# A change to a kernel

A Trainium2 kernel in Tile. Each change is traced through the code before it is run; then its result is given, and at the end why.

## The inputs

From the reference program:

~~~python
D_MODEL = 2048
BATCH = 1
SEQ = 512
DEPTH = 1
CHUNK = 64
HEAD_DIM = 128
N_HEADS_SB = 8
N_HEADS_FOX = 8
W_SB = N_HEADS_SB * HEAD_DIM
W_FOX = N_HEADS_FOX * HEAD_DIM
MIX_WIDTH = W_SB + W_FOX
IN_COLS = 3 * W_SB + 3 * W_FOX + N_HEADS_FOX
D_FF = 4 * D_MODEL
Q_BLOCK = 128
EPS = 1e-6
kernel_name = "hybrid_stickbreaking_fox_block"
_drawn_inputs = setup_inputs
def setup_inputs(seed: int = 0) -> dict:
    key = jax.random.key(seed)
    ks = jax.random.split(key, 12)
    f32 = jnp.float32
    x = jax.random.normal(ks[0], (BATCH, SEQ, D_MODEL), f32)
    g_attn = 1.0 + 0.05 * jax.random.normal(ks[1], (DEPTH, D_MODEL), f32)
    w_in = jax.random.normal(ks[2], (DEPTH, D_MODEL, IN_COLS), f32) * D_MODEL ** -0.5
    b_f = jax.random.uniform(ks[3], (DEPTH, N_HEADS_FOX), f32, 1.0, 4.0)
    g_out_sb = 1.0 + 0.05 * jax.random.normal(ks[4], (DEPTH, W_SB), f32)
    g_out_fox = 1.0 + 0.05 * jax.random.normal(ks[5], (DEPTH, W_FOX), f32)
    w_out = jax.random.normal(ks[6], (DEPTH, MIX_WIDTH, D_MODEL), f32) * MIX_WIDTH ** -0.5
    g_mlp = 1.0 + 0.05 * jax.random.normal(ks[7], (DEPTH, D_MODEL), f32)
    w_up = jax.random.normal(ks[8], (DEPTH, D_MODEL, D_FF), f32) * D_MODEL ** -0.5
    w_down = jax.random.normal(ks[9], (DEPTH, D_FF, D_MODEL), f32) * D_FF ** -0.5
    g_final = 1.0 + 0.05 * jax.random.normal(ks[10], (D_MODEL,), f32)
    return {"x": x, "g_attn": g_attn, "w_in": w_in, "b_f": b_f,
            "g_out_sb": g_out_sb, "g_out_fox": g_out_fox, "w_out": w_out,
            "g_mlp": g_mlp, "w_up": w_up, "w_down": w_down, "g_final": g_final}
def setup_inputs(seed=0):
    import zlib
    import numpy as np
    out = dict(_drawn_inputs(seed))
    spreads = {}
    factors = {}
    for name, (base, spread) in spreads.items():
        noise = np.random.default_rng([zlib.crc32(name.encode()), seed]).standard_normal(out[name].shape)
        drawn = base * np.exp(spread * noise) if base else spread * noise
        out[name] = __import__('jax').numpy.asarray(drawn.astype(out[name].dtype))
    for name, factor in factors.items():
        out[name] = (out[name] * factor).astype(out[name].dtype)
    return out
~~~

## The kernel

This version passes the check below. Parts that the changes do not touch are left out, as marked.

~~~python
from contextlib import ExitStack
import concourse.bass as bass
import concourse.tile as tile
from concourse import mybir
from concourse._compat import with_exitstack
from concourse.masks import make_identity
F32 = mybir.dt.float32
F32R = mybir.dt.float32r
AF = mybir.ActivationFunctionType
ALU = mybir.AluOpType
PSUM = bass.MemoryType.PSUM
P = 128
NT = 512
TB = NT // P
D = 2048
KC = D // P
NH = 8
# ... lines 18 to 23 left out
NU = DFF // P // 2
# ... lines 25 to 28 left out
def block_kernel(ctx, tc, x, g_attn, w_in, b_f, g_out_sb, g_out_fox, w_out, g_mlp, w_up, w_down, g_final, y):
    nc = tc.nc
    pe, act, dve, pool, sp = nc.tensor, nc.scalar, nc.vector, nc.gpsimd, nc.sync
# ... lines 32 to 34 left out
    cp = ctx.enter_context(tc.tile_pool(name="const", bufs=1))
    wp = ctx.enter_context(tc.tile_pool(name="w", bufs=3))
# ... lines 37 to 40 left out
    dp = ctx.enter_context(tc.tile_pool(name="dp", bufs=1, space=bass.MemoryType.DRAM))
    lows, last_heads = [None], [None] * 5
    def split(hi, lo, src, scale=None):
        if scale is None:
            ins = act.copy(hi, src)
            lows[0] = dve.tensor_tensor(lo, src, hi.bitcast(F32), op=ALU.subtract)
        else:
            ins = act.mul(hi, src, scale)
# ... lines 49 to 77 left out
    ident = cp.tile([P, P], F32, name="ident")
# ... lines 79 to 84 left out
    g_up, g_sb, g_fx = g_rest[:, :KC], g_rest[:, KC:KC + NH], g_rest[:, KC + NH:]
# ... lines 86 to 89 left out
    sums = cp.tile([P, TB, 4], F32, name="ss1")
    ss1, last_sum, before_last = sums[:, :, :2], sums[:, 0, 2:3], sums[:, 1, 2:3]
    ss2 = cp.tile([P, TB, 4], F32, name="ss2")
# ... lines 93 to 98 left out
    A_ORDER = (1, 4, 5, 6, 2, 7, 3)
    ROOMS = [f"f{c}{p}" for c in "hl" for p in A_ORDER]
    EARLY = [ROOMS[i] for i in (0, 1, 2, 3, 12, 13, 6, 7)]
    form1 = ctx.enter_context(tc.tile_pool(name="form1", bufs=1, reuse_waits="tile"))
# ... lines 103 to 110 left out
    class Plan:
        def __init__(self):
            self.jobs = []
        def at(self, t, f, *args):
            self.jobs.append((t, len(self.jobs), f, args))
        def run(self):
            for _, _, f, args in sorted(self.jobs, key=lambda j: j[:2]):
                f(*args)
    class Piece:
        def __init__(self, src, a, b):
            self.src, self.a, self.b = src, a, b
# ... lines 122 to 124 left out
        def source(self):
            return self.raw
        def cast(self):
            self.hi, self.lo = (w.rearrange("p (a b) -> p a b", a=self.a) for w in hi_lo(self.a * self.b))
            act.copy(self.hi, self.source())
        def low(self):
            lows[0] = dve.tensor_tensor(self.lo, self.source(), self.hi.bitcast(F32), op=ALU.subtract)
# ... lines 132 to 147 left out
        def tile(*args, **kwargs):
            acc_turn[0] += 1
            return accs[1 - acc_turn[0] % 2].tile(*args, **kwargs)
# ... lines 151 to 163 left out
    with ExitStack() as stage:
        vf = stage.enter_context(tc.tile_pool(name="vf", bufs=1, reuse_waits="tile"))
        vq = [stage.enter_context(tc.tile_pool(name="vq0", bufs=1, side="right", reuse_waits="tile"))]
        vps = [stage.enter_context(tc.tile_pool(name=f"v{c}", bufs=1, space=PSUM, reuse_waits="tile")) for c in "xyz"]
# ... lines 168 to 181 left out
        plan = Plan()
# ... lines 183 to 207 left out
        def square_x(half, t, out=None):
            x_ = xt[half][:, :, t, :]
# ... lines 210 to 234 left out
        t0, step = 5.9, 1.93
        mm_at = {j: t0 + step * n for n, j in enumerate(seq)}
        pieces, room = {}, {}
        class Placed(Piece):
            def __init__(self, raw):
                self.raw, self.a, self.b = raw, *raw.shape[1:]
# ... lines 241 to 280 left out
        for k in range(2, K8):
# ... lines 282 to 286 left out
            cast, low = (-2.4, -1.4) if k == 2 else (-5.36, -3.91)
# ... lines 288 to 349 left out
        class Product(Piece):
            def __init__(self, p, group, a, T, first):
                self.p, self.a0, self.T, self.group = p, a, T, group
                self.a, self.b, self.first = 2, NV, first
                self.names = {1: ("11",), 2: ("21",), 3: ("22",), 5: ("11", "12", "11"), 6: ("11", "22", "11"),
                              4: ("21", "21", "11"), 7: ("12", "22", "12")}[p]
            def source(self):
                if self.p == 1 and self.group == 1:
                    return early_11[self.a0 // 4][:, self.a0 % 4:self.a0 % 4 + 2]
                return quads[self.group][self.names[0]][:, self.a0:self.a0 + 2]
            def sum(self):
                out, u, v = (quads[self.group][n][:, self.a0:self.a0 + 4] for n in self.names)
                dve.tensor_tensor(out, u, v, op=ALU.subtract)
# ... lines 363 to 368 left out
            def multiply(self):
                ps = self.T[0]
                for t in range(2):
                    ts = slice(t * P, (t + 1) * P)
                    for i in range(2):
                        k = self.a0 + i
                        lh, ll = self.left(k)
                        mm3(ps[:, t, :NV], lh[:, ts], ll[:, ts], self.hi[:, i, :], self.lo[:, i, :],
                            self.first and k == 0, k == K8 - 1)
# ... lines 378 to 390 left out
        def product(p, group, T, new=None, leads=(6.4, 4.2, 2.6)):
            t = TV + STARTS[group][p]
            if new is not None:
                plan.at(t - 0.01, new_bank, T, new)
            for n, a in enumerate(range(0, K8, 2)):
                w = Product(p, group, a, T, new is not None)
                tm = t + TP / 4 * n
                if group == 1:
                    if len(w.names) > 1 and a % 4 == 0:
                        plan.at(TV + SUMS[p][a // 4], w.sum)
                    plan.at(TV + CASTS[p][n], w.cast)
                    plan.at(TV + LOWS[p][n], w.low)
                else:
                    if len(w.names) > 1 and a % 4 == 0:
                        plan.at(tm - leads[0], w.sum)
                    plan.at(tm - leads[1], w.cast)
                    plan.at(tm - leads[2], w.low)
                plan.at(tm, w.multiply)
# ... lines 409 to 437 left out
        def added(name, T, t0, group, j):
            out = keep[name]
            for i in range(2):
                dve.scalar_tensor_tensor(out[:, i, :], T[0][:, i, :NV], r1s[0][:, t0 + i:t0 + i + 1], out[:, i, :], op0=ALU.mult, op1=ALU.add)
            sp.dma_start(vd[group][:, t0:t0 + 2, j * NV:(j + 1) * NV], out)
# ... lines 443 to 509 left out
        def open_quads():
            xr_cm.__exit__(None, None, None)
            vq.append(stage.enter_context(tc.tile_pool(name="vq1", bufs=1, side="right", reuse_waits="tile")))
# ... lines 513 to 517 left out
        for group in (1, 2):
# ... lines 519 to 521 left out
            T = {c: [None] for c in "xyz"}
# ... lines 523 to 542 left out
        for piece, load, cast, low in zip(first_pieces, (5.9, 6.0, END + 6 * TP), (21.1, 35.0, END + 7 * TP - 3.5), (22.55, 37.15, END + 7 * TP - 1.5)):
# ... lines 544 to 561 left out
    with tc.tile_pool(name="att", bufs=1, side="right", reuse_waits="tile") as at, \
            tc.tile_pool(name="attp", bufs=1, space=PSUM, reuse_waits="tile") as atp:
# ... lines 564 to 569 left out
        plan = Plan()
# ... lines 571 to 575 left out
            w = now["rw"] = at.tile([P, NT], F32, tag="uh4", name="rw")
# ... lines 577 to 621 left out
        class Head:
            def __init__(self, i):
                self.i, self.h = i, order[i]
# ... lines 625 to 684 left out
            def p_high(self):
                if self.i < 2 * NH - 1:
                    self.ph, self.pl = wide("ph", F32R), wide("pl", F32R)
                else:
                    both = at.tile([P, 2, 1280], F32R, tag="ws", name="p_last")
# ... lines 690 to 693 left out
            def product(self):
                v, hs = v_of[self.i // 2], slice(self.i % 2 * P, (self.i % 2 + 1) * P)
                if self.i == 2 * NH - 1:
                    oq = atp.tile([P, 1536], F32, tag="s", name="oq")
                    self.o, self.q = oq[:, :NT], oq[:, NT:2 * NT]
                else:
                    self.o, self.q = atp.tile([P, NT], F32, tag="o", name="o"), None
                for j in range(TB):
                    n = NT - j * P
                    js = slice(OFF_T[j], OFF_T[j] + n)
                    last_heads[0] = mm3(self.o[:, j * P:], v[0][:, j, hs], v[1][:, j, hs], self.ph[:, js], self.pl[:, js], j == 0, j == TB - 1)
# ... lines 705 to 737 left out
        class WeightSums:
            def __init__(self, m, ds, place):
                self.m, self.ds, self.place, self.n = m, ds, place, len(ds) * NT
            def load(self, sides=(0, 1)):
# ... lines 742 to 744 left out
                for s in sides:
                    src = w_out[(2 * self.m + s) * P:(2 * self.m + s + 1) * P].rearrange("p (j c) -> p j c", j=2)
                    sp.dma_start(self.b[:, 2 * s:2 * s + 2], src[:, :, self.ds[0] * NT:self.ds[0] * NT + self.n])
            def high(self, i):
                self.both = at.tile([P, 2, NT], F32R, tag="thi", name="tboth")
                act.copy(self.both[:, 0], self.q[(0, 2)[i]][:, :NT])
            def low(self, i):
                dve.tensor_tensor(self.both[:, 1], self.q[(0, 2)[i]][:, :NT], self.both[:, 0].bitcast(F32), op=ALU.subtract)
                sp.dma_start(wraws[i][:, self.m // 2, :, self.m % 2], self.both.bitcast(F32))
            def sum(self, i):
                out, u, v = ((0, 1, 0), (1, 3, 1), (3, 3, 0), (2, 2, 3))[i]
                dve.tensor_tensor(self.q[out], self.q[u], self.q[v], op=ALU.subtract)
# ... lines 757 to 759 left out
            def low_6(self):
                t2 = self.q[3][:, :NT]
# ... lines 762 to 810 left out
        TRI, TPER = 0.681, 27.05
        heads = [Head(i) for i in range(2 * NH)]
        T0 = 0.0
        begin_ = [T0 - 21.8] + [T0 + 0.0 + TPER * n for n in range(2 * NH)]
        for n in range(2 * NH + 1):
            t = TPER * n
            i_s, i_o = n - 1, n - 2
            if n < 2 * NH:
                pieces = []
                for a, (which, hf) in enumerate(((0, 0), (0, 1), (1, 0), (1, 1))):
# ... lines 821 to 823 left out
                    cast, low = ((-11.7, -6.9), (0.3, 5.4), (5.6, 10.9), (12.45, 13.95))[a]
                    load = cast - 16 if n != 2 or a else -21.4
                    if n == 1:
                        load = -23.0 if a == 0 else load
                        cast, low = ((-7.0, -5.0), (-3.0, -2.0), (2.9, 3.9), (8.5, 9.5))[a]
                    if n == 0:
                        cast, low, load = 16.3, 18.2, 0.3
# ... lines 831 to 840 left out
            else:
                pieces = []
                for a in range(4):
# ... lines 844 to 846 left out
                    cast, low = ((-11.7, -6.9), (0.3, 3.3), (9.0, 10.0), (13.0, 14.5))[a]
                    pieces.append(w.plan(plan, t + cast - 16, t + cast, t + low))
                unit = 0
# ... lines 850 to 870 left out
            if 0 <= i_o < 2 * NH - 2:
                H = heads[i_o]
                plan.at(t + 0.68, H.product)
# ... lines 874 to 878 left out
        for i, dt in ((2 * NH - 2, 1.0), (2 * NH - 1, 3.0)):
            H = heads[i]
            plan.at(t_end + dt, H.product)
# ... lines 882 to 886 left out
        for dt, f in ((16.25, widen_r1), (17.0, turn_r1), (17.5, lambda: act.copy(rb, now["rb"]))):
# ... lines 888 to 894 left out
        plan.run()
# ... lines 896 to 900 left out
    form2 = ctx.enter_context(tc.tile_pool(name="form2", bufs=1, reuse_waits="tile"))
    class form:
        @staticmethod
        def tile(*args, tag, **kwargs):
            return (form1 if tag in EARLY else form2).tile(*args, tag=tag, **kwargs)
    G_ORDER = (1, 2, 6, 5, 7, 3, 4)
    G = {p: [form.tile([P, NH, 2 * P], F32R, tag=ROOMS[2 * i + c], name=f"g{p}") for c in range(2)]
         for i, p in enumerate(G_ORDER)}
    F = {p: [None, None] for p in A_ORDER}
    def f_parts(p, a):
        t_ = F[p][a // 2 % 2]
        return [t_[:, a // 4 * 2 + a % 2, c, :] for c in range(2)]
    def f_both(p, a):
        return F[p][a // 2 % 2][:, a // 4 * 2 + a % 2].rearrange("p c n -> p (c n)")
    PAIRS = (0, 1, 4, 5, 6, 7, 2, 3)
    sm = ctx.enter_context(tc.tile_pool(name="sm", bufs=2, reuse_waits="tile"))
    xp_cm = tc.tile_pool(name="xp", bufs=1, reuse_waits="tile")
    xp = xp_cm.__enter__()
    ops, turns = ExitStack(), ExitStack()
    trp = turns.enter_context(tc.tile_pool(name="tr1", bufs=2, space=PSUM, side="right", reuse_waits="tile"))
    xd = [dp.tile([P, TB, NT], F32, name=f"xd{n}") for n in range(4)]
    def a_source(p, c, s=None):
        a11, a21, a12, a22 = (c[:, :, i, j:j + 2 * P] for i in range(2) for j in (0, 2 * P))
        s = a22 if s is None else s
        if p == 5:
            dve.tensor_tensor(s, a21, a22, op=ALU.add)
        if p == 6:
            dve.tensor_tensor(s, s, a11, op=ALU.subtract)
        if p == 7:
            dve.tensor_tensor(a21, a11, a21, op=ALU.subtract)
        if p == 3:
            dve.tensor_tensor(a12, a12, s, op=ALU.subtract)
# ... lines 933 to 938 stand in the diff
            cols = slice(2 * u * P, 2 * (u + 1) * P)
            rows_ = w_up.rearrange("(a i p) f -> i p a f", i=2, p=P)
            self.rows = rows_[0][:, :, cols], rows_[1][:, :, cols]
            self.b = []
            if u >= 2:
                self.load(0)
# ... lines 945 to 961 stand in the diff
                dve.tensor_tensor(b11, b12, b11, op=ALU.subtract)
# ... lines 963 to 972 stand in the diff
        def room(self, p):
            return [w.rearrange("p (a b) -> p a b", b=P) for w in hi_lo(2 * NT)]
        def parts(self, p):
            src = self.source(p)
            hi, lo = self.room(p)
            split(hi, lo, src)
            return hi, lo
        def multiply(self, p, parts):
            hi, lo = parts
            if self.A is None:
                self.A, self.C, self.B = (ups.tile([P, NT], F32, tag=c, name=f"ps{c}") for c in "acb")
                self.rest = self.B[:, 2 * P:]
                if not self.both:
                    self.A, self.B, self.C = (q[:, :2 * P] for q in (self.A, self.B, self.C))
            ps = {1: self.A, 6: self.A, 7: self.A, 4: self.A, 2: self.B, 5: self.C, 3: self.C}[p]
            if self.both:
                narrow_first = p in (2, 3, 4)
                for narrow in (narrow_first, not narrow_first):
                    for a in PAIRS:
                        last = a == PAIRS[-1] and narrow != narrow_first
                        if narrow:
                            ins = pe.matmul(ps[:, 2 * P:], lo[:, a, :], f_parts(p, a)[0], start=False, stop=last, skip_group_check=True)
                        else:
                            ins = pe.matmul(ps, hi[:, a, :], f_both(p, a), start=a == PAIRS[0] and p in (1, 5), stop=last, skip_group_check=True)
                return ins
            if p == 2:
                pe.matmul(self.rest, hi[:, 0, :], f_parts(p, PAIRS[0])[0], start=True, stop=True, skip_group_check=True)
# ... lines 1000 to 1009 stand in the diff
                    hidden[0] = sg[0].tile([P, 2, 2, NT], F32, tag="c", name="c", bufs=2)
                self.pair = hidden[0]
                self.c = hidden[0][:, self.u % 2]
                self.m6 = sm.tile([P, 2 * P], F32, tag="m6", name="m6l")
            if p == 2:
                self.l = sg[0].tile([P, 2, NT], F32, tag="l", name="l")
            t1, t2 = slice(0, 2 * P), slice(2 * P, NT)
            if p == 1:
                act.copy(self.B, self.A)
            at_ = {6: (1, t1), 2: (0, t1), 7: (1, t2), 4: (0, t2)}.get(p)
            if at_ is not None:
                ps = self.B if p == 2 else self.A
                act.copy(self.c[:, at_[0], at_[1]], ps[:, :2 * P])
                act.copy(self.m6 if p == 6 else self.l[:, at_[0], at_[1]], ps[:, 2 * P:])
        def sums(self, p):
            t1, t2 = slice(0, 2 * P), slice(2 * P, NT)
            if p == 7:
                for q, ps in ((self.c, self.C[:, :2 * P]), (self.l, self.C[:, 2 * P:])):
                    dve.tensor_tensor(q[:, 1, t2], q[:, 1, t2], ps, op=ALU.add)
            if p == 3:
                dve.tensor_tensor(self.c[:, 1, t1], self.c[:, 1, t1], self.C[:, :2 * P], op=ALU.add)
                dve.tensor_tensor(self.l[:, 1, t1], self.m6, self.C[:, 2 * P:], op=ALU.add)
                dve.tensor_tensor(self.c, self.c, self.l, op=ALU.add)
        def squares(self):
            act.activation(self.c, self.c, AF.Relu)
# ... lines 1035 to 1053 stand in the diff
                if p == 6:
# ... lines 1055 to 1066 stand in the diff
                act.activation(self.c, self.c, AF.Square)
    aps, bps, cps = (ops.enter_context(tc.tile_pool(name=f"{c}ps", bufs=1, space=PSUM, reuse_waits="tile")) for c in "abc")
    A, B, C = (q.tile([P, 2, NT], F32, name=f"acco{c}") for c, q in zip("abc", (aps, bps, cps)))
    A, B = (A, B), (B, A)
    S_OF = xp.tile([P, NH, 2 * P], F32, tag="hr1", name="s12")
    out_rows = w_out.rearrange("(m s p) c -> s p m c", s=2, p=P)
    def g_form(p, *parts):
        for m0, m1 in parts:
            a_form(p, mixed[:, 2 * m0:2 * m1].rearrange("p (m s) n -> p m s n", s=2), [g[:, m0:m1, :] for g in G[p]])
# ... lines 1076 to 1080 left out
    def out_piece(p, db, m0):
        hi, lo = (w.rearrange("p (a b) -> p a b", a=2) for w in hi_lo(2 * NT))
        if db == 0 and p in (1, 2):
            begun_ = [sp.dma_start(w.bitcast(F32), wraws[p - 1][:, m0 // 2, i]) for i, w in enumerate((hi, lo))][1]
        elif db == 0 and p == 6:
            begun_ = sp.dma_start(hi.bitcast(F32), whigh[:, m0 // 2])
            sp.dma_start(lo.bitcast(F32), wsums[:, m0 // 2, 3, db])
# ... lines 1088 to 1091 left out
        ps = {2: B[db], 5: C, 3: C}.get(p, A[db])
        for t in range(2):
            ts = slice(t * P, (t + 1) * P)
# ... lines 1095 to 1098 left out
    def out_weights(p, db, m0):
        raw = wp.tile([P, 2, NT], F32, tag="wraw", name="wo")
        cols = slice(db * NT, (db + 1) * NT)
        if p in (1, 2, 3):
            i, j = {1: (0, 0), 2: (1, 0), 3: (1, 1)}[p]
            begun_ = sp.dma_start(raw, out_rows[i][:, m0:m0 + 2, j * 2 * NT:(j + 1) * 2 * NT][:, :, cols])
        else:
            begun_ = sp.dma_start(raw, wsums[:, m0 // 2, {5: 0, 7: 1, 4: 2, 6: 3}[p], db])
        return raw, begun_
    units, casts = [], [None]
    first_loads = [(u, k, slice(a, a + 2)) for u in range(2) for k in range(2) for a in range(0, KC // 2, 2)]
    hr, quarter = [[None, None], [None, None]], {}
    def begin(t, j, db):
        if t + j + db == 0:
            quarter[t, j] = wp.tile([P, 2, NT], F32, tag="wraw", name="x2")
        else:
            quarter[t, j] = xp.tile([P, 2, NT], F32, tag="x2", name="x2", bufs=3)
        sp.dma_start(quarter[t, j], xq[:, 2 * t:2 * t + 2, (2 * j + db) * NT:(2 * j + db + 1) * NT])
    def take(p, db):
        q, ps = {1: ((0, 0), A[db]), 5: ((1, 1), C), 6: ((0, 1), A[db]), 2: ((0, 0), B[db]), 7: ((1, 1), A[db]),
# ... lines 1119 to 1144 stand in the diff
        a_form(p, hr[db][j], [F[p][db][:, 2 * j:2 * j + 2, c, :] for c in range(2)])
    pending = []
    for db in range(2):
        if db == 1:
            begin(0, 0, db)
        else:
            for p in (1, 2):
                g_form(p, (4, 8), (0, 2), (2, 3))
            with tc.issue_after(last_heads[2].ins):
# ... lines 1154 to 1157 left out
            with tc.issue_after(last_heads[3].ins):
                out_piece(1, 0, 6)
            with tc.issue_after(last_heads[2].ins):
                with tc.issue_after(last_heads[0].ins):
                    out_piece(1, 0, 0)
                    out_piece(2, 0, 4)
                with tc.issue_after(last_heads[1].ins):
# ... lines 1165 to 1170 left out
            last_heads[4] = lows[0]
        for i, p in enumerate(G_ORDER):
            for m0 in (2,) if db == 0 and p in (1, 2) else (4, 6, 0, 2):
                ins = out_piece(p, db, m0)
                if pending:
                    with tc.issue_after(casts[0].ins), tc.issue_after(lows[0].ins):
                        left_form(*pending.pop(0))
                if (db or p in (3, 4)) and m0 in (6, 2) and first_loads:
                    with tc.issue_after(ins.ins):
                        u, k, a = first_loads.pop(0)
                        units[u].load(k, a)
                if db == 0 and p in (6, 5, 7) and m0 == 2:
                    with tc.issue_after(ins.ins):
                        begin(*{6: (0, 1), 5: (1, 1), 7: (1, 0)}[p], db)
                if db == 0 and p in (6, 5) and m0 != 4:
                    with tc.issue_after(last_heads[4].ins):
                        g_form({6: 7, 5: 3}[p], {6: (4, 8), 0: (0, 2), 2: (2, 4)}[m0])
            if db == 0 and p == 5:
# ... lines 1189 to 1191 left out
                rw = ctx.enter_context(tc.tile_pool(name="rw", bufs=5, side="right", reuse_waits="tile"))
                units += [Unit(0), Unit(1)]
# ... lines 1194 to 1201 left out
            if len(squares) > 0:
                with ExitStack() as order_:
                    if casts[0] is not None:
                        order_.enter_context(tc.issue_after(casts[0].ins))
                    take_squares()
            if p in (2, 7, 3):
                turn_quarter(*{2: (0, 0), 7: (1, 1), 3: (0, 1)}[p], db)
            if db == 1 and p == 6:
                left_form(1, 1, 0)
            if db == 1 and p == 3:
                left_form(1, 1, 1)
                for j in range(2):
                    left_form(2, 1, j)
# ... lines 1215 to 1222 stand in the diff
    ups_cm = tc.tile_pool(name="ups", bufs=2, space=PSUM, reuse_waits="tile")
    ups = ups_cm.__enter__()
    GROUPS = [(0, 3), (3, 3)] + [(u, 4) for u in range(6, NU - 2, 4)]
    ufd, at_unit = {}, {}
    for u0, n in GROUPS:
        ufd[u0, n] = {p: dp.tile([P, 2, n, 2 * P], F32, name=f"ufd{p}_{u0}") for p in range(1, 8)}
        for j in range(n):
            at_unit[u0 + j] = (u0, n), j
    usd = [dp.tile([P, 2, 2, NT], F32, name=f"usd{u}") for u in range(2)]
    def form_steps(p, c, u):
        src = a_source(p, c)
        yield
        st = wp.tile([P, 2, 2, 2 * P], F32R, tag="wraw", name="st")
        act.copy(st[:, 0], src)
        yield
        dve.tensor_tensor(st[:, 1], src, st[:, 0].bitcast(F32), op=ALU.subtract)
        (g0, j0), (g1, j1) = (at_unit[u + i] for i in range(2))
        if g0 == g1:
            sp.dma_start(ufd[g0][p][:, :, j0:j0 + 2, :], st.bitcast(F32))
        else:
            for i, (g, j) in enumerate(((g0, j0), (g1, j1))):
                sp.dma_start(ufd[g][p][:, :, j, :], st[:, :, i, :].bitcast(F32))
    def last_steps(u, h):
        yield
        st = wp.tile([P, 2, NT], F32R, tag="wraw", name="su")
        act.copy(st[:, 0], hidden[0][:, u, h])
        yield
        dve.tensor_tensor(st[:, 1], hidden[0][:, u, h], st[:, 0].bitcast(F32), op=ALU.subtract)
        sp.dma_start(usd[u][:, :, h, :], st.bitcast(F32))
    ORDER = (1, 5, 2, 6, 3, 7, 4)
    UF_AT = dict(zip(ORDER, (1, 5, 6, 2, 7, 4, 3)))
# ... lines 1254 to 1258 left out
    def load_uf(p, group):
        uf[p] = form.tile([P, 2, group[1], 2 * P], F32R, tag=f"fh{UF_AT[p]}", name=f"uf{p}")
        sp.dma_start(uf[p].bitcast(F32), ufd[group][p])
    def load_b(group, db):
# ... lines 1263 to 1265 left out
        for s in range(2):
            for j in range(2):
                t_ = rw.tile([P, n, NT], F32, tag="rw", name="wd")
                c0 = j * 2 * NT + db * NT
                sp.dma_start(t_, rows_[s][:, :, c0:c0 + NT])
                b.append(t_)
        return b
    def multiply_down(ps, p, u0, hi, lo, first, last):
        m = hi.shape[1]
        for t in range(2):
            ts = slice(t * P, (t + 1) * P)
            for u in range(m):
                mm3(ps[:, t, :], uf[p][:, 0, u0 + u, ts], uf[p][:, 1, u0 + u, ts], hi[:, u, :], lo[:, u, :],
                    first and u == 0, last and u == m - 1)
    def down_source(p, b, u0, m):
        b11, b12, b21, b22 = (t_[:, u0:u0 + m] for t_ in b)
        if p == 5:
            dve.tensor_tensor(b11, b12, b11, op=ALU.subtract)
        if p == 6:
            dve.tensor_tensor(b11, b22, b11, op=ALU.subtract)
        if p == 4:
            dve.tensor_tensor(b21, b21, b11, op=ALU.subtract)
        if p == 7:
            dve.tensor_tensor(b12, b22, b12, op=ALU.subtract)
        return {1: b11, 2: b21, 5: b11, 6: b11, 4: b21, 7: b12, 3: b22}[p]
    def down_take(p, db, ps, first):
        if first:
            if p not in M:
                M[p] = form.tile([P, 2, 2, NT], F32, tag=f"fl{SUM_AT[p]}", name=f"m{p}")
            act.copy(M[p][:, :, db, :], ps)
        else:
            dve.tensor_tensor(M[p][:, :, db, :], M[p][:, :, db, :], ps, op=ALU.add)
    def down_room(m):
        return [w.rearrange("p (a b) -> p a b", a=m) for w in hi_lo(m * NT)]
    def second(p, b, db, n):
        src = down_source(p, b, 0, n)
        ps = M1[db] if p == 1 else dps.tile([P, 2, NT], F32, tag="dps", name="accd")
        for u0 in range(0, n, 2):
            m = min(2, n - u0)
            hi, lo = down_room(m)
            casts[0] = split(hi, lo, src[:, u0:u0 + m, :])
# ... lines 1307 to 1309 left out
    def add_residual(p, db):
        t0, j = {2: (0, 0), 3: (0, 1), 4: (1, 0), 7: (1, 1)}[p]
        r = wp.tile([P, 2, NT], F32, tag="wraw", name="xr")
        sp.dma_start(r, xd[2 * j + db][:, 2 * t0:2 * t0 + 2, :])
        yield
        for t in range(2):
            act.mul(r[:, t], r[:, t], v2[:, 2 * t0 + t:2 * t0 + t + 1])
        yield
        dve.tensor_tensor(M[p][:, :, db, :], M[p][:, :, db, :], r, op=ALU.add)
        if p == 7:
            dve.tensor_tensor(M[4][:, :, db, :], M[4][:, :, db, :], r, op=ALU.subtract)
# ... lines 1321 to 1349 stand in the diff
    ev = cp.tile([P, TB], F32, name="ev")
    dve.scalar_tensor_tensor(ev, v2, EPS, v2, op0=ALU.mult, op1=ALU.mult)
    xp_cm.__exit__(None, None, None)
    hx = ctx.enter_context(tc.tile_pool(name="hx", bufs=1, reuse_waits="tile"))
    more_parts.append(lambda: parts_at(hx, "hx"))
    sg_cm = tc.tile_pool(name="sg", bufs=1, reuse_waits="tile")
    sg.append(sg_cm.__enter__())
    turns.close()
    mps_cm = tc.tile_pool(name="mps", bufs=1, space=PSUM, side="right", reuse_waits="tile")
    mps = mps_cm.__enter__()
    M1 = [mps.tile([P, 2, NT], F32, tag="m1", name="m1_0")]
    todo += [(q, hidden[0], 0) for q in A_ORDER]
    class FirstDown:
        def source(self, i):
            return b_first[0][:, 2 * i:min(2 * i + 2, GROUPS[0][1])]
        def room(self, i):
            m = min(2, GROUPS[0][1] - 2 * i)
            return [w.rearrange("p (a b) -> p a b", a=m) for w in hi_lo(m * NT)]
        def multiply(self, i, parts):
            multiply_down(M1[0], 1, 2 * i, *parts, i == 0, i == 1)
        def copies(self, i):
            pass
        sums = copies
    made = {2: Unit(2), NU: FirstDown()}
    steps = [(u - i, p, n) for u in range(2, NU)
             for n, (i, p) in enumerate(((0, 1), (1, 4), (0, 5), (1, 3), (0, 6), (0, 2), (0, 7))) if u - i >= 2]
    steps += [(NU, 0, -1), (NU - 1, 4, -1), (NU, 1, -1), (NU - 1, 3, -1)]
    srcs, rooms = {}, {}
    def at_step(k):
        return (made[steps[k][0]], steps[k][1]) if 0 <= k < len(steps) else (None, None)
    def step_source(k):
        w, p = at_step(k)
        if w is not None and k not in srcs and k not in rooms:
            srcs[k] = w.source(p)
    def step_cast(k):
        w, p = at_step(k)
        if w is not None and k not in rooms:
            rooms[k] = w.room(p)
            act.copy(rooms[k][0], srcs[k])
    def step_low(k):
        w, p = at_step(k)
        if w is not None and k in srcs:
            hi, lo = rooms[k]
            lows[0] = dve.tensor_tensor(lo, srcs.pop(k), hi.bitcast(F32), op=ALU.subtract)
    going, later, pair_next = [], [], None
    def form_low():
        if going and going[0][1] == 2:
            next(going.pop()[0], None)
        if todo and not going:
            job = todo.pop(0)
            going.append([(form_steps if len(job) == 3 else last_steps)(*job), 1])
# ... lines 1401 to 1406 stand in the diff
        for k in range(len(steps)):
            n = steps[k][2]
            if n == 0 and steps[k][0] + 1 < NU:
                made[steps[k][0] + 1] = Unit(steps[k][0] + 1)
            if n == 0 and steps[k][0] + 1 == NU:
                for p in ORDER:
                    load_uf(p, GROUPS[0])
                b_first = load_b(GROUPS[0], 0)
            w, p = at_step(k - 1)
# ... lines 1416 to 1421 stand in the diff
            if later and next(later[0], 1):
                later.pop()
            step_low(k + 2)
            if n == 3:
                step_source(k + 5)
            step_source(k + 4)
            if w is not None:
                w.sums(p)
                if p == 3:
                    later.append(w.squares())
                    if w.u % 2 == 1 and w.u < NU - 2:
                        pair_next = w
# ... lines 1434 to 1440 stand in the diff
                w.multiply(p, rooms.pop(k))
    w, p = at_step(len(steps) - 1)
    w.finish(p)
    ups_cm.__exit__(None, None, None)
    mps2_cm = tc.tile_pool(name="mps2", bufs=1, space=PSUM, side="right", reuse_waits="tile")
    mps2 = mps2_cm.__enter__()
    M1.append(mps2.tile([P, 2, NT], F32, tag="m1", name="m1_1"))
    dps_cm = tc.tile_pool(name="dps", bufs=2, space=PSUM, reuse_waits="tile")
    dps = dps_cm.__enter__()
    more_parts.append(lambda: parts_at(form, "fl3"))
    turn[0] = 2 + len(more_parts)
    ws, us = {}, [None, None]
    def last_weights(n, at_):
        raw = rw.tile([P, 4, NT], F32, tag="rw", name="wl")
        f = 2 * (NU - 2)
        sp.dma_start(raw, w_down[f * P:(f + 4) * P, n * NT:(n + 1) * NT].rearrange("(a p) c -> p a c", p=P))
        for u in range(2):
            t_ = at_[u]([P, 2, 2, NT], f"ws{n}_{u}")
            ws[n, u] = (t_[:, 0], t_[:, 1])
            split(t_[:, 0], t_[:, 1], raw[:, 2 * u:2 * u + 2, :])
    def in_form(p):
        return lambda shape, name: form.tile(shape, F32R, tag=f"fh{UF_AT[p]}", name=name)
    def last_hidden(u, *tiles):
        us[u] = []
        for i in range(2):
            t_ = tiles[i]([P, 2, NT], f"us{u}_{i}")
            sp.dma_start(t_.bitcast(F32), usd[u][:, :, i, :])
# ... lines 1468 to 1475 left out
        g, db, i, p, u0 = down[k]
        return g, db, i, p, u0, min(2, GROUPS[g][1] - u0)
    with tc.manual_schedule(engines={pe.engine, act.engine, dve.engine}):
        for k in range(-4, len(down)):
# ... lines 1480 to 1484 left out
            if 0 <= k + 3 < len(down):
                rooms[k + 3] = down_room(down_at(k + 3)[5])
                act.copy(rooms[k + 3][0], srcs[k + 3])
# ... lines 1488 to 1492 left out
            if 0 <= k + 2 < len(down):
                dve.tensor_tensor(rooms[k + 2][1], srcs.pop(k + 2), rooms[k + 2][0].bitcast(F32), op=ALU.subtract)
            if 0 <= k + 4 < len(down):
                g1, db1, i1, p1, v0, m1 = down_at(k + 4)
                srcs[k + 4] = down_source(p1, bs[g1, db1], v0, m1)
# ... lines 1498 to 1507 left out
            if g == 2 and spare is None:
                sg_cm.__exit__(None, None, None)
                spare = ctx.enter_context(tc.tile_pool(name="spare", bufs=1, reuse_waits="tile"))
# ... lines 1511 to 1523 left out
    g, db, i, p = down[-1][:4]
# ... lines 1525 to 1533 left out
    both = form.tile([P, 2, 2, NT], F32R, tag=f"fh{UF_AT[1]}", name="us1")
# ... lines 1535 to 1538 left out
    def last_product(t, n, *banks):
        ts = slice(t * P, (t + 1) * P)
        parts = [slice(0, NT)] if (t, n) != (TB - 1, 3) else [slice(0, 2 * P), slice(2 * P, NT)]
        for ps, cols in zip(banks, parts):
            for i in range(4):
                wh, wl = ws[n, i // 2]
                mul = mm3(ps[:, cols], *(h[:, ts] for h in us[i // 2][i % 2]), wh[:, i % 2, cols], wl[:, i % 2, cols],
                          i == 0, i == 3)
        order_ = ExitStack()
        for j, (ps, cols) in enumerate(zip(banks, parts)):
            x2_ = x2(t, n)[:, cols]
            ins = dve.tensor_tensor(x2_, x2_, ps[:, cols], op=ALU.add)
# ... lines 1551 to 1613 left out
    for db in range(2):
# ... lines 1615 to 1617 left out
    four, mul = [], None
    for t in range(2, TB):
        for n in range(4):
# ... lines 1621 to 1623 left out
            with ExitStack() as order_:
                if mul is not None:
                    order_.enter_context(tc.issue_after(mul.ins))
                mul, ins = last_product(t, n, *banks)
# ... lines 1628 to 1655 left out
~~~

## The check

Each version is built for the chip and then run in the instruction-level simulator with its race detector on. The run must end, and the outputs must be finite and agree with the reference within bounds. A version can fail by a data race, a semaphore race, a deadlock, NaN or inf, wrong values, a read of memory that it has not written, or a refusal by the build. The simulator fills memory that was never written with NaN and refuses most reads of bytes that still belong to an earlier tile. Tile gives a tile its slot at its first write; tiles of one tag take their slots in the order in which the code first writes them, while other ready work may be reordered; a deadlock over slots is found when the kernel is built.

## Change 1, to the kernel above

~~~diff
--- before.py
+++ after.py
@@ -933,6 +933,7 @@
         return {1: a11, 2: a12, 5: s, 6: s, 4: a22, 7: a21, 3: a12}[p]
     def a_form(p, c, out, s=None):
         split(*out, a_source(p, c, s))
+    summed = {}
     class Unit:
         def __init__(self, u):
             self.u = u
@@ -945,17 +946,18 @@
                 self.load(1)
             self.A = None
             self.both = u >= 2
-            self.summed = False
+            self.summed = u < 2
         def load(self, i, a=slice(0, KC // 2)):
             if a.start == 0:
                 self.raw = rw.tile([P, KC // 2, 2 * P], F32, tag="rw", name="wu")
                 self.b.append([self.raw[:, :, j * P:(j + 1) * P] for j in range(2)])
             sp.dma_start(self.raw[:, a], self.rows[i][:, a])
-        def sums_ahead(self):
+        def sum_ahead(self, p):
             (b11, b12), (b21, b22) = self.b
-            dve.tensor_tensor(b11, b12, b11, op=ALU.subtract)
-            dve.tensor_tensor(b12, b22, b12, op=ALU.subtract)
-            self.summed = True
+            if p == 5:
+                dve.tensor_tensor(b11, b12, b11, op=ALU.subtract)
+            else:
+                dve.tensor_tensor(b12, b22, b12, op=ALU.subtract)
         def source(self, p):
             (b11, b12), (b21, b22) = self.b
             if p == 5 and not self.summed:
@@ -963,10 +965,7 @@
             if p == 6:
                 dve.tensor_tensor(b11, b22, b11, op=ALU.subtract)
             if p == 4:
-                with ExitStack() as order_:
-                    if self.summed:
-                        order_.enter_context(tc.issue_after(lows[0].ins))
-                    dve.tensor_tensor(b21, b21, b11, op=ALU.subtract)
+                dve.tensor_tensor(b21, b21, b11, op=ALU.subtract)
             if p == 7 and not self.summed:
                 dve.tensor_tensor(b12, b22, b12, op=ALU.subtract)
             return {1: b11, 2: b21, 5: b11, 6: b11, 4: b21, 7: b12, 3: b22}[p]
@@ -1000,10 +999,6 @@
             for a in PAIRS:
                 ins = mm3(ps, hi[:, a, :], lo[:, a, :], *f_parts(p, a), a == PAIRS[0] and p in (1, 5), a == PAIRS[-1])
             return ins
-        def product(self, p):
-            ins = self.multiply(p, self.parts(p))
-            self.finish(p)
-            return ins
         def copies(self, p):
             if p == 6:
                 if self.u % 2 == 0:
@@ -1035,19 +1030,12 @@
             yield
             act.activation(self.c, self.c, AF.Square)
         def finish(self, p):
-            if self.both:
-                self.copies(p)
-                self.sums(p)
-                if p == 3:
-                    for _ in self.squares():
-                        pass
-                return
-            if p == 2:
-                if self.u % 2 == 0:
-                    hidden[0] = rw.tile([P, 2, 2, NT], F32, tag="rw", name="c")
-                self.pair = hidden[0]
-                self.c = hidden[0][:, self.u % 2]
-            t1, t2 = slice(0, 2 * P), slice(2 * P, NT)
+            self.copies(p)
+            self.sums(p)
+            if p == 3:
+                for _ in self.squares():
+                    pass
+        def copied(self, p):
             if p in (1, 6, 7):
                 self.m = sm.tile([P, 2 * P], F32, tag="m6" if p == 6 else "m", name=f"s{p}", bufs=2 if p == 6 else 1)
                 act.copy(self.m, self.A)
@@ -1055,12 +1043,18 @@
                     self.m6 = self.m
                 if p == 1:
                     self.m1 = self.m
+            if p == 4:
+                act.copy(self.c[:, 0, 2 * P:], self.A)
+        def added(self, p):
+            t1, t2 = slice(0, 2 * P), slice(2 * P, NT)
+            if p == 2:
+                if self.u % 2 == 0:
+                    hidden[0] = rw.tile([P, 2, 2, NT], F32, tag="rw", name="c")
+                self.pair = hidden[0]
+                self.c = hidden[0][:, self.u % 2]
+                dve.tensor_tensor(self.c[:, 0, t1], self.m1, self.B, op=ALU.add)
             if p == 7:
                 dve.tensor_tensor(self.c[:, 1, t2], self.m, self.C, op=ALU.add)
-            if p == 2:
-                dve.tensor_tensor(self.c[:, 0, t1], self.m1, self.B, op=ALU.add)
-            if p == 4:
-                act.copy(self.c[:, 0, t2], self.A)
             if p == 3:
                 dve.tensor_tensor(self.c[:, 1, t1], self.m6, self.C, op=ALU.add)
                 act.activation(self.c, self.c, AF.Relu)
@@ -1119,26 +1113,33 @@
                  3: ((0, 1), C), 4: ((1, 0), A[db])}[p]
         for t in range(2) if p == 4 else [slice(0, 2)]:
             dve.tensor_tensor(quarter[q][:, t, :], quarter[q][:, t, :], ps[:, t, :], op=ALU.add)
+    def turn_group(t0, j, db, a):
+        x_ = quarter[t0, j]
+        tr = trp.tile([P, 2, 2 * P], F32, tag="tr", name="tr1")
+        for i in range(2):
+            for t in range(2):
+                pe.transpose(tr[:, i, t * P:(t + 1) * P], x_[:, t, (2 * a + i) * P:(2 * a + i + 1) * P], ident)
+        return tr
+    def take_group(t0, j, db, a, tr):
+        for i in range(2):
+            k = 4 * (2 * j + db) + 2 * a + i
+            act.mul(hr[db][j][:, a, i, t0 * 2 * P:(t0 + 1) * 2 * P], tr[:, i, :], g_up[:, k:k + 1])
     def turn_quarter(t0, j, db):
         n = 2 * j + db
         x_ = quarter[t0, j]
         if hr[db][j] is None:
             hr[db][j] = xp.tile([P, 2, 2, NT], F32, tag=f"hr{j}", name="hr")
         for a in range(2):
-            tr = trp.tile([P, 2, 2 * P], F32, tag="tr", name="tr1")
-            for i in range(2):
-                for t in range(2):
-                    pe.transpose(tr[:, i, t * P:(t + 1) * P], x_[:, t, (2 * a + i) * P:(2 * a + i + 1) * P], ident)
-            for i in range(2):
-                k = 4 * n + 2 * a + i
-                act.mul(hr[db][j][:, a, i, t0 * 2 * P:(t0 + 1) * 2 * P], tr[:, i, :], g_up[:, k:k + 1])
+            take_group(t0, j, db, a, turn_group(t0, j, db, a))
         sp.dma_start(xd[n][:, 2 * t0:2 * t0 + 2, :], x_)
         squares.append((t0, n, x_))
     squares = []
     def take_squares():
         t0, n, x_ = squares.pop(0)
         for t in range(2):
-            act.activation(x_[:, t, :], x_[:, t, :], AF.Square, accum_out=ss2[:, 2 * t0 + t, n:n + 1])
+            take_square(t0, n, x_, t)
+    def take_square(t0, n, x_, t):
+        act.activation(x_[:, t, :], x_[:, t, :], AF.Square, accum_out=ss2[:, 2 * t0 + t, n:n + 1])
     def left_form(p, db, j):
         if F[p][db] is None:
             F[p][db] = form.tile([P, 4, 2, 2 * P], F32R, tag=f"f{'hl'[db]}{p}", name=f"f{p}")
@@ -1215,8 +1216,12 @@
                 for q in (4, 5, 6):
                     left_form(q, 1, 1)
         if db == 1:
+            with tc.issue_after(lows[0].ins):
+                summed[7, 1, 1] = a_source(7, hr[1][1])
             with tc.issue_after(casts[0].ins):
                 begun = [units[0].parts(1), units[0].parts(2)]
+            for p in (5, 7):
+                units[0].sum_ahead(p)
         else:
             turn_quarter(1, 0, db)
     ops.close()
@@ -1321,29 +1326,69 @@
     hidden = {}
     todo, sg = [], []
     old = None
-    ins = units[0].multiply(1, begun[0])
-    with tc.issue_after(ins.ins):
-        turn_quarter(1, 0, 1)
-    units[0].multiply(2, begun[1])
-    units[0].finish(1)
-    units[0].finish(2)
-    for p in (1, 2):
-        ins = units[1].product(p)
-    for unit in units[:2]:
-        unit.sums_ahead()
-    left_form(4, 1, 0)
-    left_form(5, 1, 0)
-    for p in (5, 6, 7, 4, 3):
-        for j in range(2):
-            with tc.issue_after(ins.ins):
-                ins = units[j].product(p)
-            q = {5: 6, 6: 7, 7: 3}.get(p)
-            if q is not None:
-                with tc.issue_after(lows[0].ins):
-                    if (q, j) != (6, 0):
-                        left_form(q, 1, 1 - j)
-    while squares:
-        take_squares()
+    class Left:
+        def __init__(self, p, j):
+            self.p, self.c, self.at = p, hr[1][j], slice(2 * j, 2 * j + 2)
+        def sum(self):
+            self.src = a_source(self.p, self.c)
+        def cast(self):
+            if self.p == 4:
+                self.sum()
+            if F[self.p][1] is None:
+                F[self.p][1] = form.tile([P, 4, 2, 2 * P], F32R, tag=f"fl{self.p}", name=f"f{self.p}")
+            self.out = [F[self.p][1][:, self.at, c, :] for c in range(2)]
+            act.copy(self.out[0], self.src)
+        def low(self):
+            lows[0] = dve.tensor_tensor(self.out[1], self.src, self.out[0].bitcast(F32), op=ALU.subtract)
+    class FirstProduct:
+        def __init__(self, u, p):
+            self.unit, self.p, self.src = units[u], p, None
+        def sum(self):
+            self.src = self.unit.source(self.p)
+        def cast(self):
+            if self.src is None:
+                self.sum()
+            self.parts = self.unit.room(self.p)
+            act.copy(self.parts[0], self.src)
+        def low(self):
+            lows[0] = dve.tensor_tensor(self.parts[1], self.src, self.parts[0].bitcast(F32), op=ALU.subtract)
+        def multiply(self):
+            self.unit.multiply(self.p, self.parts)
+    plan, groups = Plan(), {}
+    last = (1, 0, 1)
+    plan.at(-2.9, units[0].multiply, 1, begun[0])
+    plan.at(0.0, units[0].multiply, 2, begun[1])
+    for a in range(2):
+        plan.at(2.95, lambda a=a: groups.update({a: turn_group(*last, a)}))
+        plan.at(4.05 + 0.95 * a, lambda a=a: take_group(*last, a, groups[a]))
+        plan.at((14.0, 19.7)[a], lambda a=a: take_square(1, 1, quarter[1, 0], a))
+    plan.at(2.96, lambda: sp.dma_start(xd[1][:, 2:4, :], quarter[1, 0]))
+    for u, p, begin_, total, cast, low in (
+            (1, 1, 3.8, None, -1.9, -0.8), (1, 2, 6.7, None, 0.5, 3.4), (0, 5, 9.75, None, 3.0, 4.65), (1, 5, 12.45, None, 7.2, 8.5),
+            (0, 6, 16.05, 10.4, 11.65, 12.85), (1, 6, 18.2, 11.6, 12.9, 14.8), (0, 7, 21.1, None, 15.6, 17.4), (1, 7, 24.0, None, 18.6, 19.3),
+            (0, 4, 26.9, 20.5, 21.8, 23.0), (1, 4, 29.8, 21.75, 24.4, 25.1), (0, 3, 32.7, None, 27.3, 29.2), (1, 3, 35.6, None, 30.2, 30.9)):
+        w = FirstProduct(u, p)
+        if total is not None:
+            plan.at(total, w.sum)
+        for t, f in ((cast, w.cast), (low, w.low), (begin_, w.multiply)):
+            plan.at(t, f)
+    for p, j, total, cast, low in ((7, 1, None, -1.0, 1.5), (4, 0, None, 5.95, 7.1), (5, 0, 7.8, 8.45, 9.7), (6, 0, 14.1, 14.85, 16.0),
+                                   (7, 0, 16.7, 17.45, 18.6), (3, 1, 24.2, 25.5, 26.35), (3, 0, 27.0, 28.4, 28.5)):
+        w = Left(p, j)
+        if total is not None:
+            plan.at(total, w.sum)
+        elif p == 7:
+            w.src = summed[7, 1, 1]
+        plan.at(cast, w.cast)
+        plan.at(low, w.low)
+    for t, f, u, p in ((0.1, "copied", 0, 1), (6.2, "added", 0, 2), (6.8, "copied", 1, 1), (12.5, "added", 1, 2), (18.25, "copied", 0, 6),
+                       (21.15, "copied", 1, 6), (24.05, "copied", 0, 7), (24.9, "added", 0, 7), (26.95, "copied", 1, 7),
+                       (27.7, "added", 1, 7), (29.85, "copied", 0, 4), (32.75, "copied", 1, 4)):
+        plan.at(t, getattr(units[u], f), p)
+    for t, p in ((2.2, 5), (5.9, 7)):
+        plan.at(t, units[1].sum_ahead, p)
+    with tc.manual_schedule(engines={pe.engine, act.engine, dve.engine}):
+        plan.run()
     v2 = cp.tile([P, TB], F32, name="v2")
     dve.tensor_reduce(v2, ss2, axis=mybir.AxisListType.X, op=ALU.add)
     dve.tensor_scalar(v2, v2, 1.0 / D, EPS, op0=ALU.mult, op1=ALU.add)
@@ -1401,6 +1446,8 @@
             next(going[0][0])
     with tc.manual_schedule(engines={pe.engine, act.engine, dve.engine}):
         for k in range(3):
+            if k == 2:
+                units[0].added(3)
             for step in (step_source, step_cast, step_low):
                 step(k)
         step_source(3)
@@ -1416,6 +1463,8 @@
             if w is not None:
                 w.copies(p)
             step_cast(k + 3)
+            if k == 0:
+                units[1].added(3)
             if going and going[0][1] == 1:
                 going[0][1] = 2
                 next(going[0][0])
@@ -1434,7 +1483,7 @@
             if not later and pair_next is not None:
                 todo += [(q, pair_next.pair, pair_next.u - 1) for q in A_ORDER]
                 pair_next = None
-            if n in (1, 3, 6, 5 if steps[k][0] % 2 else 2) or steps[k][0] < 4:
+            if n in (1, 3, 6, 5 if steps[k][0] % 2 else 2):
                 form_low()
             w, p = at_step(k)
             if w is not None:
~~~

### Trace

1. The diff, hunk by hunk.
- `summed = {}` is a new function-level dict.
- `Unit.summed` becomes `u < 2`. `sums_ahead` is split into `sum_ahead(p)`. The `issue_after` around p == 4 goes.
- `product` is removed. `finish` keeps only its wide branch. `copied` and `added` take over the narrow evacuation (tags `m`, `m6`, and `rw` for `c`).
- `turn_quarter` is split into `turn_group`/`take_group` (tag `tr`), and `take_squares` into `take_square`.
- `a_source(7, hr[1][1])` and unit 0's two sums are made at the end of the `db == 1` pass.
- The loop over units 0 and 1 and `while squares` are replaced by a `Plan` under `manual_schedule`.
- `added(3)` moves into the main loop's `manual_schedule` block, and `form_low` loses its `steps[k][0] < 4` calls.

2. Are unit 0's in-place weight sums in a legal order? `begun` reads b11 and b21 first, then `sum_ahead(5)` makes b11 = b12 - b11 and `sum_ahead(7)` makes b12 = b22 - b12.
- Product 5 reads b11 at 3.0 and 4.65, and 6 overwrites it at 10.4.
- Product 6 is cast at 11.65 and lowered at 12.85. Then 4 changes b21 at 20.5, after product 2 has read it.
- Product 7 reads b12 at 15.6 and 17.4. Product 3 reads the untouched b22.
- `source` skips sums 5 and 7 because `summed` is True, so neither is made twice.

3. Unit 1. Product 1 reads b11 at -1.9 and -0.8, and `sum_ahead(5)` follows at 2.2. Product 2 reads b21 at 0.5 and 3.4. `sum_ahead(7)` runs at 5.9, after b12 served 5. Product 5 reads at 7.2 and 8.5, 6 overwrites at 11.6, and 4 sums at 21.75 after 6's low at 14.8. Every overwrite follows the last reader.

4. Are the left forms complete and in order? The removed loop made (4,0), (5,0), then (6,0), (7,1), (7,0), (3,1), (3,0). The new list has those seven pairs.
- For j = 1, `left_form` of 4, 5, 6 runs at p == 3, then `summed[7, 1, 1]` makes a21 = a11 - a21. The key is read back as `summed[7, 1, 1]`.
- For j = 0, a21 and a22 arrive from `take_group` at 4.05 and 5.0. Form 4 reads a22 at 5.95 and 7.1, 5 adds into it at 7.8 with its low at 9.7, 6 subtracts at 14.1, 7 changes a21 at 16.7, and 3 uses s at 27.0.
- `hr[1][0]` already exists from `turn_quarter(0, 0, 1)` at p == 2.

5. Does each `multiply` follow both its operands?
- Product 5 of unit 0 at 9.75 follows the left low at 9.7 and the weight low at 4.65.
- Product 6 at 16.05 follows 16.0 and 12.85. Product 7 at 21.1 follows 18.6, 1.5 and 17.4.
- Product 4 at 26.9 follows 7.1 and 23.0. Product 3 at 32.7 follows 28.5, 26.35 and 29.2.
- Unit 1's lows at -0.8, 3.4, 8.5, 14.8, 19.3, 25.1, 30.9 precede 3.8, 6.7, 12.45, 18.2, 24.0, 29.8, 35.6.

`F[7][1]` and `F[3][1]` are made in `cast` on the first j. The second j finds them not None and fills the other slice.

6. PSUM. A accumulates 1, 6, 7, 4. Is each partial sum read before the next product?
- Unit 0: products at -2.9, 16.05, 21.1, 26.9; `copied` at 0.1, 18.25, 24.05, 29.85.
- Unit 1: products at 3.8, 18.2, 24.0, 29.8; `copied` at 6.8, 21.15, 26.95, 32.75.
- C after 5 is read by `added(7)` at 24.9 and 27.7, before product 3 at 32.7 and 35.6. B is read at 6.2 and 12.5.

Product 2 clears bits through `self.rest`, as the Trainium skill's PSUM page describes: clearing touches bits of that bank only, and A, B, C are separate 2 KiB tiles. Unit 2 takes unit 0's slots. Its C is first needed by product 5, after `units[0].added(3)`; unit 3's comes after `units[1].added(3)` at k == 0. Each addition has only one PSUM operand, meeting that page's VectorE limit.

7. Small slots. Tag `m` has one buffer: written at 0.1, read at 6.2; written at 6.8, read at 12.5; 24.05 and 24.9; 26.95 and 27.7. No new writer precedes the old reader. `m6` has two buffers, read by the two `added(3)` calls before units 2 and 3 write theirs. Tag `tr` has two slots for the two groups written at 2.95. `c` is the fifth `rw` tile beside four weight tiles, first written at 6.2, before any `copied` that uses it.

8. Could the weight rooms deadlock? Counting casts against multiplies issued, the most held is three, at 3.0 (1.1, 1.2, 0.5) and at 15.6 (0.6, 1.6, 0.7). `hi_lo` is left out. The main loop, whose casts and multiplies are unchanged, casts k + 3 before multiplying k, so it holds four, and one source (`hx`) is appended just before it. That points to at least three here. The number of `hi_lo` calls is still fourteen.

9. Does removing `while squares` lose a square? In the p order 1, 2, 6, 5, 7, 3, 4 of the second half: p = 1 pops the first half's last entry, 2 appends, 6 pops, 7 appends, 3 pops then appends, 4 pops. The list is empty. Only quarter (1, 0) remains, and it never enters the list: its squares are planned at 14.0 and 19.7 into `ss2[:, 2:4, 1:2]`. Its store to `xd[1][:, 2:4, :]` is at 2.96 and the transposes at 2.95, so both are recorded before the in-place square.

10. Fewer `form_low` calls: are forms still stored before `load_uf`? Each call finishes one job and starts another. Unit 2's row calls at n = 2 and 6, unit 3's at n = 1, 3, 5, 6, making six. The seventh job starts at unit 4, n = 1, and ends at n = 2. Pair (2, 3) is queued after its p == 3, near unit 4, n = 4. Eight calls per pair serve seven jobs, so no backlog grows. Pair (2, 3) finishes near unit 6, n = 3, before unit 6's p == 6 copy needs a third `c`. `load_uf` for units 0 to 2 comes at unit 31.

11. The first pair's `c` now holds its `rw` slot until its seventh form job ends, at unit 4, n = 2. Unit 4's loads need two of the remaining four slots, and unit 2 frees them: b11/b12 after p == 4's sum, b21/b22 after p == 3's low, issued by unit 3, n = 1. Unit 4's first cast is at unit 3, n = 4, so no cycle closes. The first form reads `hidden[0]` at k = 1, after both `added(3)` calls with Relu and Square.

12. Forecast: no fault is expected. The riskiest new access is product 5 of unit 0 at 9.75, just after the left form's low at 9.7; the plan's sort keeps that low first. The remaining doubt is the hidden room count of step 8.

Verdict before the run: it passes the check (chance of passing: 86 in 100).

### Result

The version passed the check. It also gave the right result on a Trainium2 chip.

## Why change 1 passed

A near version read memory that it had not written, or went out of bounds:

~~~text
RuntimeError: Attempt to read data for sbuf tensor f5_6851 (id: 867) accessed memory that's potentially conflicting with
  - g7_5614 (line 905, id: 696)
~~~

From that version to this one:

~~~diff
--- before.py
+++ after.py
@@ -1365,6 +1365,6 @@
     plan.at(2.96, lambda: sp.dma_start(xd[1][:, 2:4, :], quarter[1, 0]))
     for u, p, begin_, total, cast, low in (
-            (1, 1, 3.8, None, -1.9, -0.8), (1, 2, 6.7, None, 0.5, 3.4), (0, 5, 9.55, None, 3.0, 4.65), (1, 5, 12.45, None, 7.2, 8.5),
-            (0, 6, 15.3, 10.4, 11.65, 12.85), (1, 6, 18.2, 11.6, 12.9, 14.8), (0, 7, 21.1, None, 15.6, 17.4), (1, 7, 24.0, None, 18.6, 19.3),
+            (1, 1, 3.8, None, -1.9, -0.8), (1, 2, 6.7, None, 0.5, 3.4), (0, 5, 9.75, None, 3.0, 4.65), (1, 5, 12.45, None, 7.2, 8.5),
+            (0, 6, 16.05, 10.4, 11.65, 12.85), (1, 6, 18.2, 11.6, 12.9, 14.8), (0, 7, 21.1, None, 15.6, 17.4), (1, 7, 24.0, None, 18.6, 19.3),
             (0, 4, 26.9, 20.5, 21.8, 23.0), (1, 4, 29.8, 21.75, 24.4, 25.1), (0, 3, 32.7, None, 27.3, 29.2), (1, 3, 35.6, None, 30.2, 30.9)):
         w = FirstProduct(u, p)
~~~

The tightest places are unit 0's products 5 and 6, each 0.05 after a left low; the message concerns product 5. For narrow units, `multiply` issues `mm3(... *f_parts(p, a) ...)` over `PAIRS`, which ends in a = 2, 3. By `f_parts` these are rows 0 and 1 of `F[5][1]`, the j = 0 slice. Its low half is written by `Left(5, 0).low`, planned at 9.7.

`Plan.run` sorts by time, so `(0, 5, 9.75, ...)` issues the product after that write. The near version had 9.55. The matmuls were then written before the low, so they could not depend on it and read the previous holder's bytes.

The message fits exactly. `G` gives p = 7 the rooms `ROOMS[8]` and `ROOMS[9]`, which are fl4 and fl5. `F[5][1]` has tag fl5, while `F[5][0]` sits in fh5, which was g2's. So "f5 ... conflicting with g7" is the right-hand f5 tile, and its unwritten low half for j = 0, since the cast at 8.45 had already filled the high half and `left_form(q, 1, 1)` with q = 5 the j = 1 slice.

The same edit moves product 6 from 15.3 to 16.05, past `Left(6, 0).low` at 16.0. That second early read was hidden behind the first (not run by itself).

The rule that most reads of bytes still belonging to an earlier tile are refused comes from the check's text, and the message shows one such read refused.

The trace in hindsight. The forecast was right. Step 5 decided it by setting 9.75 against 9.7 and 16.05 against 16.0, the two margins the near version lacks; step 12 named the first as the riskiest access. Step 10 is two steps early where it queues pair (2, 3) "near unit 4, n = 4": there `later` only receives the squares, and `if not later and pair_next is not None` first holds at n = 6, which leaves its finish near unit 6, n = 3 as stated. Step 11's first read is one step early: at k = 1 `a_source` for p = 1 only returns a slice, and `act.copy` reads it at k = 2. Neither slip bears on the verdict. Step 8 rested on a guess, "points to at least three here", because `hi_lo` is left out. The pass settles that the rooms sufficed, and with it the slot outcome that steps 7, 10 and 11 forecast. The chip run gave the right result too.

To carry over. When a hand-timed plan replaces program order, check for each product that every operand half it reads, the low part of the last slice included, has an earlier planned time than the product itself.
